# A change to a kernel

A Trainium2 kernel in Tile. Each change is traced through the code before it is run; then its result is given, and at the end why.

## The inputs

From the reference program:

~~~python
D_MODEL = 1024
BATCH = 1
SEQ = 512
DEPTH = 2
GRID_W = 64
CTX_LEN = 256
HEAD_DIM = 64
ROPE_THETA = 10000.0
Q_BLOCK = 128
EPS = 1e-6
B_WIDTH = D_MODEL // 4
B_GROUPS = 4
B_GROUP_DIM = B_WIDTH // B_GROUPS
POOL_WINDOWS = (2, 4, 8, 16)
A_WIDTH = D_MODEL - B_WIDTH
A_Q_HEADS = A_WIDTH // HEAD_DIM
A_KV_HEADS = A_Q_HEADS // 3
A_GROUP = A_Q_HEADS // A_KV_HEADS
A_KV_WIDTH = A_KV_HEADS * HEAD_DIM
A_IN_WIDTH = A_WIDTH + 2 * A_KV_WIDTH + B_WIDTH
D_CH = D_MODEL // 4
C_QK_DIM = HEAD_DIM
C_V_DIM = 2 * HEAD_DIM
C_WIDTH = D_MODEL - D_CH
C_HEADS = C_WIDTH // C_V_DIM
CONV_WIDTH = 31
C_IN_WIDTH = 3 * C_WIDTH + 2 * D_CH
FFN_HIDDEN = -(-8 * D_MODEL // (3 * 256)) * 256
ALPHA = (2.0 * DEPTH) ** 0.25
BETA = (8.0 * DEPTH) ** -0.25
F32 = jnp.float32
RET_HEADS = 4
RET_HEAD_DIM = D_MODEL // 2 // RET_HEADS
RET_VALUE_DIM = D_MODEL // 2 // RET_HEADS
RET_CHUNK = 128
RET_WIDTH = RET_HEADS * RET_VALUE_DIM
WIN_Q_HEADS = 8
WIN_KV_HEADS = 2
WINDOW = 128
N_GROUPS = 4
def setup_inputs(seed=0):
    out = dict(first_inputs(seed))
    for name, value in second_inputs(seed + 1).items():
        if name != "x":
            out[name + "_2"] = value
    return out
def setup_inputs(seed=0):
    import zlib
    import numpy as np
    out = dict(_drawn_inputs(seed))
    spreads = {}
    factors = {'ctx': 2.786,
     'ab_q_gain': 8.0,
     'ab_k_gain': 8.0,
     'ab_pool_scale': 7.62,
     'cd_lambda_q1': 3.876,
     'cd_lambda_k1': 8.0,
     'cd_lambda_q2': 8.0,
     'cd_lambda_k2': 8.0,
     'cd_subln_gain': 6.868,
     'cd_conv_b': 8.0,
     'cd_conv_ln_g': 8.0,
     'cd_conv_ln_b': 25.54,
     'ada_b': 3.278,
     'ret_gn_gain_2': 7.971,
     'sink_logit_2': 21.692,
     'router_coarse_b_2': 20.701,
     'router_fine_b_2': 7.745}
    for name, (base, spread) in spreads.items():
        noise = np.random.default_rng([zlib.crc32(name.encode()), seed]).standard_normal(out[name].shape)
        drawn = base * np.exp(spread * noise) if base else spread * noise
        out[name] = jnp.asarray(drawn.astype(out[name].dtype))
    for name, factor in factors.items():
        out[name] = (out[name] * factor).astype(out[name].dtype)
    return out
~~~

## The kernel

This version passes the check below. Parts that the changes do not touch are left out, as marked.

~~~python
import math
from contextlib import ExitStack
import numpy as np
import concourse.bass as bass
import concourse.tile as tile
from concourse import mybir
from concourse.bass import ds
from concourse._compat import with_exitstack
F32 = mybir.dt.float32
F32R = mybir.dt.float32r
BF16 = mybir.dt.bfloat16
I32 = mybir.dt.int32
AF = mybir.ActivationFunctionType
ALU = mybir.AluOpType
AX = mybir.AxisListType
PSUM = bass.MemoryType.PSUM
P = 128
D = 1024
KB = D // P
N_LAT, N_CTX = 512, 256
N_ALL = N_LAT + N_CTX
ALPHA = (2.0 * 2) ** 0.25
# ... lines 23 to 62 left out
        for n, t0, tiles in ((N_CTX, 0, 2), (N_LAT, 2, 4)):
# ... lines 64 to 93 left out
    def at(self, part, k, c0, n, nk=1):
# ... lines 95 to 102 left out
class Kern:
    PAGES, PAIRS = 29, 4
    def __init__(self, ctx, tc, I, out, dbg):
        self.ctx, self.tc, self.nc, self.I, self.out, self.dbg = ctx, tc, tc.nc, I, out, dbg or {}
        e = ctx.enter_context
        self.per = e(tc.tile_pool(reuse_waits="tile", name="per", bufs=1))
        self.rawp = e(tc.tile_pool(reuse_waits="tile", name="rawp", bufs=4))
        self.small = e(tc.tile_pool(reuse_waits="tile", name="small", bufs=4))
        self.half = e(tc.tile_pool(reuse_waits="tile", name="half", bufs=3))
        self.ring = e(tc.tile_pool(reuse_waits="tile", name="ring", bufs=self.PAIRS))
        self.arena = e(tc.tile_pool(reuse_waits="tile", name="arena", bufs=self.PAGES))
        self.ps = e(tc.tile_pool(reuse_waits="tile", name="ps", bufs=4, space=PSUM))
    def pt(self, name, shape, dt=F32):
        return self.per.tile(shape, dt, name=name, tag=name, bufs=1)
    def sm(self, shape, name, dt=F32, bufs=4):
        return self.small.tile(shape, dt, name=name, tag=name, bufs=bufs)
    def pg(self, shape, dt, name):
        return self.arena.tile(shape, dt, name=name, tag="pg")
    def hp(self, shape, name, dt=F32, ring="ha"):
        return self.half.tile(shape, dt, name=name, tag=ring, bufs=2 if ring == "ha" else 3)
    def rg(self, shape, dt, name, r):
        return self.ring.tile(shape, dt, name=name, tag=f"r{r}")
    def b1(self, name="b1"):
        return self.ps.tile([P, 512], F32, name=name, tag="b1", bufs=4)
    def b2(self, name="b2"):
        return self.ps.tile([P, 1024], F32, name=name, tag="b2", bufs=2)
    def raw(self, src, a, b, eng=None):
        t = self.rawp.tile([P, 2048], F32, name="raw", tag="raw")
        v = t[:, :a * b].rearrange("p (a b) -> p a b", a=a)
        (eng or self.nc.sync).dma_start(v, src)
        return v
    def bc_row(self, row_ap, n, name, scale=None):
# ... lines 135 to 147 left out
    def split(self, src, shape, name="w"):
        nc = self.nc
        hi, lo = self.rg(shape, F32R, name + "h", 0), self.rg(shape, F32R, name + "l", 1)
        nc.scalar.activation(hi, src, AF.Copy)
        nc.vector.tensor_sub(lo, src, hi.bitcast(F32))
        return hi, lo
# ... lines 154 to 158 left out
    def mm3(self, out, ah, al, bh, bl, start, stop):
        mm = self.nc.tensor.matmul
        mm(out, ah, bh, start=start, stop=False)
        mm(out, ah, bl, start=False, stop=False)
        mm(out, al, bh, start=False, stop=stop)
    def evac_hilo(self, hi, lo, ps, scale=None):
# ... lines 165 to 171 left out
    def put_cat(self, cat, k0, nk, c0, ps, scale=None):
# ... lines 173 to 181 left out
        nc, I = self.nc, self.I
# ... lines 183 to 187 left out
        self.ident = self.sq[:, 0, :]
# ... lines 189 to 192 left out
        ps = self.b1()
# ... lines 194 to 199 left out
        nc, I = self.nc, self.I
# ... lines 201 to 213 left out
        ps = self.b1()
# ... lines 215 to 229 left out
        nc, I = self.nc, self.I
# ... lines 231 to 257 left out
    def mod_cols(self, l, which, lc, lnkey, name):
# ... lines 259 to 266 left out
        else:
            lg = self.col(lnkey[0], lnkey[2]).rearrange("p (q j) -> p q j", q=2)
# ... lines 269 to 293 left out
        nc.scalar.activation(z, x, AF.Identity, bias=sd[:, 2:3], scale=sd[:, 1:2])
# ... lines 295 to 329 left out
    def proj_tile(self, parts, X, t0, n, name="pj"):
        ps = self.b1(name)
# ... lines 332 to 356 left out
    def ffn(self, l, X, tiles, first, x, g2, pre, tail):
        nc, I = self.nc, self.I
# ... lines 359 to 365 left out
        def gemm1(pr):
# ... lines 367 to 371 left out
            for c0, n in chunks:
                for j in range(2):
                    if j not in W:
                        W[j] = (self.split(rg[:, :, j * P:(j + 1) * P], [P, KB, P]),
                                self.split(ra[:, :, j * P:(j + 1) * P], [P, KB, P]))
                    if c0 >= N_CTX and H[1][j] is None:
                        H[1][j] = self.pg([P, 2, 512], F32R, "hl")
                    ps = self.b2("ag")
                    for o, (wh, wl) in ((512, W[j][0]), (0, W[j][1])):
                        for k in range(KB):
                            self.mm3(ps[:, o:o + n], wh[:, k, :], wl[:, k, :], X.at(0, k, c0, n), X.at(1, k, c0, n),
                                     k == 0, k == KB - 1)
# ... lines 384 to 387 left out
                    nc.scalar.activation(hh, sg[:, :n], AF.Copy)
                    nc.vector.tensor_sub(hpart(H, j, 1, c0, n), sg[:, :n], hh.bitcast(F32))
            return H
        def gemm2(pr, H, tail):
            rw = self.raw(w_out[pr * 256:(pr + 1) * 256, :].rearrange("(j p) f -> p j f", p=P), 2, D)
            wp = [self.split(rw[:, j, :].rearrange("p (a f) -> p a f", a=2), [P, 2, 512]) for j in range(2)]
            if pr == npair - 1:
                pre()
            for t in tiles:
                for o in range(2):
                    ps = self.b1("y")
                    for j in range(2):
                        self.mm3(ps, hpart(H, j, 0, t * P, P), hpart(H, j, 1, t * P, P), wp[j][0][:, o, :], wp[j][1][:, o, :],
# ... lines 401 to 416 left out
    def rope_pair(self, x, C, S, m, w):
        nc = self.nc
        g, h = x.shape[1], x.shape[2]
# ... lines 420 to 423 left out
        for a in range(m):
            for s in range(2):
                nc.gpsimd.tensor_mul(ov[:, :, :, a, s, :], xv[:, :, :, a, 1 - s, :],
                                     sv[:, :, a, s, :].unsqueeze(2).to_broadcast([P, g, h, w]))
        nc.vector.tensor_mul(t1, x, C.unsqueeze(2).to_broadcast([P, g, h, 2 * m * w]))
        nc.vector.tensor_add(x, t1, t2)
    def rms_heads(self, x, d, eng=None):
        nc = self.nc
        g = x.shape[1]
# ... lines 433 to 437 left out
        ss = self.sm([P, 2, 16], "ss")
        nc.vector.reduce_sum(ss[:, 0, :g], sq, axis=AX.X)
        nc.scalar.activation(ss[:, 0, :g], ss[:, 0, :g], AF.Sqrt, bias=self.eps[:, 0:1], scale=1.0 / d)
        nc.vector.reciprocal(ss[:, 1, :g], ss[:, 0, :g])
        nc.vector.tensor_mul(x, x, ss[:, 1, :g].unsqueeze(2).to_broadcast([P, g, d]))
    def flip(self, dst, srcs, eng):
        nc = self.nc
        ps = self.b1("fl")
        n = len(srcs) * P
        for j, s in enumerate(srcs):
            nc.tensor.transpose(ps[:, j * P:(j + 1) * P], s.bitcast(F32), self.ident)
        if eng == 0:
            nc.scalar.activation(dst, ps[:, :n], AF.Copy)
        else:
            nc.vector.tensor_copy(dst, ps[:, :n])
    def flip_rows(self, pr, s_n, PT, c0):
        nc = self.nc
        for a in range(0, s_n, 4):
            b = min(s_n, a + 4)
            tp = self.b1("pt")
            for s in range(a, b):
                nc.tensor.transpose(tp[:, (s - a) * P:(s - a + 1) * P], pr[:, s * P:(s + 1) * P], self.ident)
            src = tp[:, :(b - a) * P].rearrange("p (s q) -> p s q", q=P)
            if a == 0:
                nc.scalar.activation(PT[:, a:b, c0:c0 + P], src, AF.Copy)
            else:
                nc.vector.tensor_copy(PT[:, a:b, c0:c0 + P], src)
    def soft_exp(self, ps, n, scale):
        nc = self.nc
        nm = self.sm([P, 4], "nm")
        nc.vector.tensor_reduce(nm[:, 0:1], ps[:, :n], axis=AX.X, op=ALU.max, negate=True)
        if scale != 1.0:
            nc.vector.tensor_scalar(nm[:, 1:2], nm[:, 0:1], scale, None, op0=ALU.mult)
        b = nm[:, 1:2] if scale != 1.0 else nm[:, 0:1]
        pr = self.rg([P, 768], F32, "pr", 0)
        nc.scalar.activation(pr[:, :n], ps[:, :n], AF.Exp, bias=b, scale=scale, accum_out=nm[:, 2:3])
        nc.vector.reciprocal(nm[:, 3:4], nm[:, 2:3])
        return pr, nm
    def x_load(self, ts, src):
        self.x = {t: self.pg([P, D], F32, f"x{t}") for t in ts}
# ... lines 478 to 483 left out
        I = self.I
        return I["ctx"][0, t * P:(t + 1) * P, :] if t < 2 else I["x"][0, (t - 2) * P:(t - 1) * P, :]
    def start0(self):
        nc, tc = self.nc, self.tc
        steps = self.ada_start(0)
        x0 = [self.pg([P, D], F32, "x0") for t in range(6)]
        for t in range(6):
            nc.scalar.dma_start(x0[t], self.x_src(t))
        lat = [self.pg([P, 2, 512], F32, "xr") for _ in range(4)]
        cx = [self.pg([P, 4, 256], F32, "xr") for _ in range(2)]
        for t in range(6):
            for h in range(2):
                ps = self.b1("tr")
                for j in range(4):
                    k = 4 * h + j
                    nc.tensor.transpose(ps[:, j * P:(j + 1) * P], x0[t][:, k * P:(k + 1) * P], self.ident)
                if t < 2:
                    nc.scalar.activation(cx[h][:, :, t * P:(t + 1) * P], ps.rearrange("p (k f) -> p k f", k=4), AF.Copy)
                else:
                    for i in range(2):
                        nc.scalar.activation(lat[2 * h + i][:, :, (t - 2) * P:(t - 1) * P],
                                             ps[:, 256 * i:256 * i + 256].rearrange("p (k f) -> p k f", k=2), AF.Copy)
# ... lines 506 to 508 left out
        X = XT(self)
        for lc in (1, 0):
            G, B = GB[lc]
            c0, n = (0, 256) if lc else (256, 512)
            for k in range(KB):
                v = cx[k // 4][:, k % 4, :] if lc else lat[k // 2][:, k % 2, :]
                h = X.at(0, k, c0, n)
                nc.scalar.activation(h, v, AF.Identity, bias=B[:, k:k + 1], scale=G[:, k:k + 1])
                nc.vector.tensor_scalar(v, v, G[:, k:k + 1], B[:, k:k + 1], op0=ALU.mult, op1=ALU.add)
                nc.vector.tensor_sub(X.at(1, k, c0, n), v, h.bitcast(F32))
        return X, steps[8:]
    def layer0(self, X, extra):
        nc, I = self.nc, self.I
        extra = list(extra)
        RL = [self.pg([P, 4, 4, 64], F32, "RL") for _ in range(4)]
# ... lines 524 to 530 stand in the diff
        nc.gpsimd.tensor_scalar(gq, gq, 0.125, None, op0=ALU.mult)
        tab = self.pg([P, 2, 2, 4, 64], F32, "tab")
        for i, g in enumerate((gq, gk)):
            nc.gpsimd.tensor_mul(tab[:, i, 0], rope[:, :, 0:64], g.unsqueeze(1).to_broadcast([P, 4, 64]))
            for a in range(2):
                for s in range(2):
                    o = 32 * a + 16 * s
                    q = 32 * a + 16 * (1 - s)
                    nc.gpsimd.tensor_mul(tab[:, i, 1, :, o:o + 16], rope[:, :, 64 + o:80 + o],
                                         g[:, q:q + 16].unsqueeze(1).to_broadcast([P, 4, 16]))
        vu = [self.pg([P, 2, 512], F32, "vu") for _ in range(3)]
        def norm_rot(o):
            r = RC[o]
            self.rms_heads(r.rearrange("p t h d -> p (t h) d"), 64)
            for h0, nh, g in ((0, 8, gq),) if o == 0 else ((0, 4, gq), (4, 4, gk)):
                nc.vector.tensor_mul(r[:, :, h0:h0 + nh, :], r[:, :, h0:h0 + nh, :],
                                     g.unsqueeze(1).unsqueeze(1).to_broadcast([P, 2, nh, 64]))
# ... lines 548 to 550 left out
        def sink(o):
            def f(t, ps):
                if o == 2:
                    nc.scalar.activation(vu[t // 2][:, t % 2, :], ps, AF.Copy)
                    return
                if t < 2:
                    nc.scalar.activation(RC[o][:, t], ps.rearrange("p (h d) -> p h d", d=64), AF.Copy)
                    return
                for i in range(2):
                    nc.scalar.activation(RL[2 * o + i][:, t - 2], ps[:, 256 * i:256 * i + 256].rearrange("p (h d) -> p h d", d=64), AF.Copy)
# ... lines 561 to 574 left out
        for t0, nt in ((0, 2), (2, 4)):
# ... lines 576 to 580 left out
            for b in range(2):
                ps = self.b1("pool")
# ... lines 583 to 591 left out
                nc.scalar.activation(pl[:, :n], ps[:, :n], AF.Copy)
                ps = self.b1("mix")
                nc.tensor.matmul(ps[:, :n], wpool[:, b, :], pl[:, :n], start=True, stop=True)
                self.evac_hilo(cat.at(0, 6 + b, t0 * P, n), cat.at(1, 6 + b, t0 * P, n), ps[:, :n], scale=self.vs[:, b:b + 1])
        def halves(h):
            return (slice(0, 2), RC[h // 8][:, :, h % 8, :]), (slice(2, 6), RL[h // 4][:, :, h % 4, :])
        def flip_k(kv):
            kT = []
            ks = [self.rg([P, 6, 2, 64], F32R, "ks", 1) for _ in range(2)]
            for ts, r in halves(12 + kv):
                rk = r.unsqueeze(2).to_broadcast([P, ts.stop - ts.start, 2, 64])
                nc.scalar.activation(ks[0][:, ts], rk, AF.Copy)
# ... lines 604 to 610 left out
        def flip_q(h):
            qs = self.rg([P, 6, 2, 64], F32R, "qs", 1)
            for ts, r in halves(h):
                nc.scalar.activation(qs[:, ts, 0, :], r, AF.Copy)
# ... lines 615 to 619 left out
        def weigh(hp, t):
            n = (2 if t < 2 else 6) * P
            out = []
            for h in (2 * hp, 2 * hp + 1):
                ps = self.b2("sc")
# ... lines 625 to 633 left out
        def attend(hp, t, rows):
# ... lines 635 to 639 left out
            ps = self.b1("o")
# ... lines 641 to 649 left out
        for hp in range(6):
            for t in range(6):
                rows = weigh(hp, t)
                for _ in range(min(2, len(extra))):
                    extra.pop(0)()
# ... lines 655 to 663 left out
        while extra:
            extra.pop(0)()
# ... lines 666 to 671 left out
    def residual(self, tiles, gain, bias):
        gb, bb = self.bc_row(gain, D, "lng", ALPHA), self.bc_row(bias, D, "lnb", ALPHA)
        for t in tiles:
            self.affine(self.nc.gpsimd, self.x[t], self.x[t], gb, bb)
    def first(self):
        nc, I = self.nc, self.I
        X, steps = self.start0()
        tiles = range(6)
# ... lines 680 to 686 left out
        X = XT(self)
# ... lines 688 to 694 left out
        def pre():
# ... lines 696 to 704 left out
        self.ffn(0, X, tiles, ((0, N_CTX), (N_CTX, N_LAT)), x, [g2[c] for c in lc], pre, tail)
# ... lines 706 to 711 left out
        X = XT(self)
# ... lines 713 to 728 left out
    def layer1(self, X):
        nc, I = self.nc, self.I
# ... lines 731 to 740 left out
        def put_heads(dst, t, ps, scale=1.0):
# ... lines 742 to 789 left out
        def s_u(t, ps):
# ... lines 791 to 793 left out
            tp = self.b1("zt")
# ... lines 795 to 879 left out
        nc, I = self.nc, self.I
# ... lines 881 to 928 left out
    def decay(self):
        nc, I = self.nc, self.I
        a = I["ret_decay_logit_2"]
        x = self.sm([P, 8], "dlx", bufs=1)
        nc.gpsimd.dma_start(x, bass.AP(tensor=a.tensor, offset=a.offset, ap=[[0, P], [1, 8]]))
# ... lines 934 to 936 left out
        nc.scalar.activation(y, w, AF.Exp, scale=-1.0)
# ... lines 938 to 947 left out
        lg = self.sm([P, 8], "dlg", bufs=1)
# ... lines 949 to 962 left out
    def even(self, X):
        nc, I = self.nc, self.I
# ... lines 965 to 976 left out
        sl = I["sink_logit_2"]
        nc.gpsimd.dma_start(sink, bass.AP(tensor=sl.tensor, offset=sl.offset, ap=[[0, P], [1, 8]]))
# ... lines 979 to 982 left out
        def s_qb(t, ps):
            for i in range(2):
                nc.scalar.activation(QB[i][:, t - 2], ps[:, 256 * i:256 * i + 256].rearrange("p (h d) -> p h d", d=64), AF.Copy,
                                     scale=0.125)
                if t == 5:
                    self.rope_pair(QB[i], rope[1][:, :, 0:64], rope[1][:, :, 64:128], 1, 32)
        def s_a(dst, scale):
            def f(t, ps):
# ... lines 991 to 995 left out
                tp = self.b1("tr")
# ... lines 997 to 1032 left out
        def window(t, qT, kT):
# ... lines 1034 to 1038 left out
            for h in range(8):
# ... lines 1040 to 1052 left out
                nc.vector.reduce_max(nm[:, 0, h:h + 1], ps[:, :n], axis=AX.X)
# ... lines 1054 to 1060 left out
            for pair in range(4):
                PT = self.pg([P, 2, 3, P], F32, "wPT")
                for i in range(2):
                    h = 2 * pair + i
                    nc.vector.tensor_scalar(prs[h], prs[h], nm[:, 4, h:h + 1], None, op0=ALU.mult)
                    tp = self.b1("wt")
                    for s in range(nb):
                        nc.tensor.transpose(tp[:, s * P:(s + 1) * P], prs[h][:, s * P:(s + 1) * P], self.ident)
                    if i:
                        nc.vector.tensor_copy(PT[:, i, :nb, :], tp[:, :n].rearrange("p (s q) -> p s q", q=P))
                    else:
                        nc.scalar.activation(PT[:, i, :nb, :], tp[:, :n].rearrange("p (s q) -> p s q", q=P), AF.Copy)
                ps = self.b1("wo")
# ... lines 1074 to 1081 left out
        kaT = [self.pg([P, 2, 512], F32, "kaT") for _ in range(2)]
# ... lines 1083 to 1090 left out
        va = [self.pg([P, 2, 512], F32, "va") for _ in range(2)]
        self.proj(w_in, 1024, 512, X, lat, s_v)
        gng = self.bc_row(I["ret_gn_gain_2"][0:1], 512, "gng")
        ga = [self.pg([P, 2, 512], F32, "ga") for _ in range(2)]
        self.proj(w_in, 1536, 512, X, lat, s_g)
        Y = [self.pg([P, 2, 4, P], F32, "Y") for _ in range(2)]
        for h in range(4):
            AT = [self.pg([P, 2, 512], F32, "AT") for _ in range(2)]
            for jb in range(4):
                ps = self.b1("rs")
                nc.tensor.matmul(ps, kaT[h // 2][:, h % 2, jb * P:(jb + 1) * P], qaT[h // 2][:, h % 2, :], start=True, stop=True)
                nc.vector.tensor_mul(AT[jb // 2][:, jb % 2, :], ps, E[h][:, 384 - P * jb:896 - P * jb])
            ps = self.b1("ry")
# ... lines 1104 to 1107 left out
            mv = self.sm([P, 4, 2], "gmv")
            for t in range(4):
                st = self.sm([P, 6], "gst")
                nc.vector.bn_stats(st, ps[:, t * P:(t + 1) * P])
                nc.vector.bn_aggr(mv[:, t, :], st)
            sd = self.sm([P, 2, 4], "gsd")
# ... lines 1114 to 1118 left out
        for t in range(4):
            y = Y[t // 2][:, t % 2]
            nc.vector.tensor_mul(y, y, ga[t // 2][:, t % 2, :].rearrange("p (h d) -> p h d", d=P))
            tp = self.b1("yt")
            for h in range(4):
                nc.tensor.transpose(tp[:, h * P:(h + 1) * P], y[:, h, :], self.ident)
            self.put_cat(cat, 0, 4, N_CTX + t * P, tp.rearrange("p (h d) -> p h d", d=P))
        return cat
    def dft_consts(self):
        I = self.I
        u = self.raw(I["c_dft_s"].rearrange("(k p) f -> p k f", p=P), 4, 512)
        s = [self.split_pg(u[:, 2 * i:2 * i + 2, :], [P, 2, 512], "dft") for i in range(2)]
        u = self.raw(I["c_dft_d"].rearrange("(k p) f -> p k f", p=P), 2, 512)
        return s, self.split_pg(u, [P, 2, 512], "dft")
    def fourier(self, xs, consts):
        nc = self.nc
        cs_, (dh, dl) = consts
        G, B = self.col("ln2_gain_2", 0), self.sm([P, 2, KB], "dc", bufs=1)
        nc.vector.tensor_scalar(B[:, 0], self.col("ln2_bias_2", 0), math.sqrt(512.0), None, op0=ALU.mult)
        X = XT(self)
        for g in range(4):
            ah, al = self.pg([P, 2, 512], F32R, "ah"), self.pg([P, 2, 512], F32R, "al")
            for b in range(2):
                f0 = (2 * g + b) * P
                ps = self.b1("f1")
                for t in range(4):
                    sh, sl = cs_[t // 2]
                    self.mm3(ps, xs[t][0][:, f0:f0 + P], xs[t][1][:, f0:f0 + P], sh[:, t % 2, :], sl[:, t % 2, :], t == 0, t == 3)
# ... lines 1147 to 1149 left out
                nc.vector.tensor_scalar(v, ps[:, 0:1], G[:, k:k + 1], B[:, 0, k:k + 1], op0=ALU.mult, op1=ALU.add)
                nc.scalar.activation(h0, v, AF.Copy)
                nc.vector.tensor_sub(al[:, b, 0:1], v, h0.bitcast(F32))
            for b in range(2):
                k = 2 * g + b
                cs, sn = slice(b * P, (b + 1) * P), slice(256 + b * P, 256 + (b + 1) * P)
                pq = self.b2("f2")
                for j in range(2):
                    self.mm3(pq[:, 0:258], dh[:, j, cs], dl[:, j, cs], ah[:, j, 0:258], al[:, j, 0:258], j == 0, j == 1)
                for j in range(2):
                    self.mm3(pq[:, 512:768], dh[:, j, sn], dl[:, j, sn], ah[:, j, 256:512], al[:, j, 256:512], j == 0, j == 1)
                q = self.hp([P, 256], "fq")
                nc.scalar.activation(q, pq[:, 512:768], AF.Copy)
# ... lines 1163 to 1167 left out
                nc.scalar.activation(h, y, AF.Copy)
                nc.gpsimd.tensor_sub(X.at(1, k, N_CTX, N_LAT), y, h.bitcast(F32))
        return X
    def moe_consts(self):
        nc = self.nc
        def io(name, shape, pattern, base, cm, dt=F32):
            t = self.pt(name, shape, dt)
            nc.gpsimd.iota(t, pattern=pattern, base=base, channel_multiplier=cm, allow_small_or_imprecise_dtypes=True)
# ... lines 1176 to 1179 left out
        self.pidx = io("pidx", [P, 1], [[0, 1]], 0, 1)
        self.tm = io("tm", [P, 4, 32], [[1, 4], [0, 32]], -32, 0)
        self.trib = self.pt("trib", [P, 2, P], BF16)
        nc.vector.tensor_copy(self.trib[:, 0, :], self.sq[:, 1, :])
        nc.vector.memset(self.trib[:, 1, :], 1.0)
    def mix_out(self, l, w, cat):
        I, x, nc = self.I, self.x, self.nc
        self.xTf = [self.pg([P, 2, 512], F32, "xTf") for _ in range(4)]
        self.xg = self.tc.dram_tile([N_LAT, D], F32, name=f"xg{l}")
        G, B = self.col("ln1_gain_2", l), self.col("ln1_bias_2", l)
        gb = self.bc_row(I["ln1_gain_2"][l:l + 1], D, "lng")
        bb = self.bc_row(I["ln1_bias_2"][l:l + 1], D, "lnb")
        wr = self.pg([P, KB + 1, 36], F32, "wr")
        nc.scalar.dma_start(wr[:, 0:KB, 0:4], I["router_coarse_w_2"][l].rearrange("(k p) e -> p k e", p=P))
        nc.scalar.dma_start(wr[:, 0:KB, 4:36], I["router_fine_w_2"][l].rearrange("(k p) e -> p k e", p=P))
        for nm, c0, n in (("router_coarse_b_2", 0, 4), ("router_fine_b_2", 4, 32)):
            a = I[nm][l:l + 1]
# ... lines 1197 to 1202 stand in the diff
                ps = self.b1("tr")
                for j in range(4):
                    nc.tensor.transpose(ps[:, j * P:(j + 1) * P], z[:, (4 * h + j) * P:(4 * h + j + 1) * P], self.ident)
                for j in range(4):
                    k = 4 * h + j
                    dst, src = self.xTf[k // 2][:, k % 2, (t - 2) * P:(t - 1) * P], ps[:, j * P:(j + 1) * P]
                    if h:
# ... lines 1210 to 1231 stand in the diff
        def sc(i, n):
            return scr[:, i, :4 * n].rearrange("p (t e) -> p t e", t=4)
        L, FM, oh0, oh1, M, T2 = (sc(i, 36 if i == 0 else 32) for i in range(6))
        C, F = L[:, :, 0:4], L[:, :, 4:36]
        def b4(a, n):
            return a.unsqueeze(2).to_broadcast([P, 4, n])
        def first_max(oh, src, m, n, w):
            nc.vector.reduce_max(m, src, axis=AX.X)
            nc.vector.tensor_tensor(oh, src, b4(m, n), op=ALU.is_equal)
            nc.vector.tensor_mul(oh, oh, w.unsqueeze(1).to_broadcast([P, 4, n]))
            v = self.sm([P, 4], "fm")
            nc.vector.reduce_max(v, oh, axis=AX.X)
            nc.vector.tensor_tensor(oh, oh, b4(v, n), op=ALU.is_equal)
        ohg, cm, ec = tl([P, 4, 4], "ohg"), tl([P, 4], "cm"), tl([P, 4, 4], "ec")
        first_max(ohg, C, cm, 4, self.wt[:, 0:4])
        pen = tl([P, 4, 4], "pen")
        nc.vector.tensor_scalar(pen, ohg, -1.0, 1.0e30, op0=ALU.add, op1=ALU.mult)
        F4, M4 = F.rearrange("p t (g e) -> p t g e", g=4), FM.rearrange("p t (g e) -> p t g e", g=4)
        nc.vector.tensor_tensor(M4, F4, ohg.unsqueeze(3).to_broadcast([P, 4, 4, 8]), op=ALU.mult)
        nc.vector.tensor_tensor(M4, M4, pen.unsqueeze(3).to_broadcast([P, 4, 4, 8]), op=ALU.add)
        m1, m2 = tl([P, 4], "m1"), tl([P, 4], "m2")
        first_max(oh0, FM, m1, 32, self.wt)
        nc.vector.scalar_tensor_tensor(FM, oh0, -3.0e30, FM, op0=ALU.mult, op1=ALU.add)
        first_max(oh1, FM, m2, 32, self.wt)
        nc.vector.tensor_add(M, oh0, oh1)
        Mb = tl([P, 4, 32], "Mb", BF16)
        nc.vector.tensor_copy(Mb, M)
        ps = self.b1("cnt")
        for t in range(4):
            for u in range(t + 1):
                nc.tensor.matmul(ps[:, t * 32:(t + 1) * 32], self.trib[:, 0 if u == t else 1, :], Mb[:, u, :],
                                 start=(u == 0), stop=(u == t))
        for t in range(4):
            nc.tensor.matmul(ps[:, 128:160], self.trib[:, 1, :], Mb[:, t, :], start=(t == 0), stop=(t == 3))
        nc.vector.scalar_tensor_tensor(T2.rearrange("p t e -> p (t e)"), ps[:, 0:128], 1.0, M.rearrange("p t e -> p (t e)"),
                                       op0=ALU.add, op1=ALU.mult)
        nc.vector.tensor_scalar(self.posm, T2, -1.0, None, op0=ALU.add)
# ... lines 1269 to 1277 stand in the diff
        nc.vector.reduce_sum(pg, ec, axis=AX.X)
        nc.vector.reciprocal(pg, pg)
        g = tl([P, 4, 4], "g")
        nc.vector.tensor_sub(g[:, 0], m2, m1)
        nc.scalar.activation(g[:, 1], g[:, 0], AF.Exp)
        nc.vector.tensor_scalar(g[:, 0], g[:, 1], 1.0, None, op0=ALU.add)
        nc.vector.reciprocal(g[:, 0], g[:, 0])
        nc.vector.tensor_mul(g[:, 2], g[:, 0], pg)
        nc.vector.tensor_mul(g[:, 3], g[:, 1], g[:, 2])
        nc.vector.tensor_mul(oh0, oh0, b4(g[:, 2], 32))
# ... lines 1288 to 1297 stand in the diff
            return self.small.tile(shape, dt, name=name, tag=name, bufs=1)
        va = tl([P, 3, 32], "va")
        for i in range(3):
            nc.vector.tensor_scalar(va[:, i, :], cnt, float(P * (i + 1)), None, op0=ALU.is_gt)
        no = tl([P, 1], "no")
        nc.vector.reduce_sum(no, va, axis=AX.XY)
        nc.vector.tensor_mul(va, va, self.cand)
        top, e8, c8, t8 = tl([P, 8], "top"), tl([P, 8], "e8"), tl([P, 8], "c8"), tl([P, 8], "t8")
        nc.vector.max(top, va.rearrange("p a b -> p (a b)"))
        nc.vector.tensor_scalar(e8, top, -1.0, 1000.0, op0=ALU.mult, op1=ALU.add)
        nc.vector.tensor_scalar(c8, e8, 32.0, None, op0=ALU.is_ge)
        nc.vector.tensor_scalar(t8, e8, 64.0, None, op0=ALU.is_ge)
        nc.vector.tensor_add(c8, c8, t8)
        nc.vector.scalar_tensor_tensor(e8, c8, -32.0, e8, op0=ALU.mult, op1=ALU.add)
# ... lines 1312 to 1318 stand in the diff
            pe, inf = self.posm[:, :, e:e + 1], self.info[:, :, e, :]
# ... lines 1320 to 1365 stand in the diff
        nc.vector.tensor_mul(h.rearrange("p k f -> p f k"), sg.rearrange("p (f k) -> p f k", k=4),
                             pgu[:, 512:1024].rearrange("p (f k) -> p f k", k=4))
        tp = self.b1("ht")
        for j in range(4):
            nc.tensor.transpose(tp[:, j * P:(j + 1) * P], h[:, j, :], self.ident)
# ... lines 1371 to 1390 stand in the diff
        x = self.x
# ... lines 1392 to 1403 stand in the diff
            ev = nc.values_load(self.tabi[0:1, 0, ds(i, 1)], min_val=0, max_val=31,
                                skip_runtime_bounds_check_because="an entry of the list of valid chunks")
            off = self.sm([P, 1], "off", bufs=1)
            nc.vector.tensor_copy(off, self.tabf[:, ds(i, 1)])
            slot = self.slots(ev, XE[2], off)
            self.expert_down(l, yb, ev, slot, self.expert_up(l, ev, slot))
        sc, hid = [], {}
        for e in range(N_EXP + 1):
# ... lines 1412 to 1420 stand in the diff
            if e == N_EXP - 3:
                late()
        ys = {}
        for t in range(4):
            ys[t] = [self.pg([P, D], F32, "ys") for _ in range(2)]
            for k in range(2):
                (nc.sync if k else nc.scalar).dma_start(ys[t][k], yb[k * N_LAT + t * P:k * N_LAT + (t + 1) * P, :])
        for t in range(4):
            xt = x[t + 2]
            for k in range(2):
                self.wide(lambda e, c: e.tensor_add(xt[:, c], xt[:, c], ys[t][k][:, c]))
            done(t, self.ln_z(xt, 1))
    def wide(self, op):
        op(self.nc.vector, slice(0, 704))
        op(self.nc.gpsimd, slice(704, D))
    def second(self, X):
        nc, I = self.nc, self.I
# ... lines 1438 to 1443 left out
        def done0(t, z):
            xs[t] = self.split_pg(z, [P, D], "fx")
            x[t + 2] = z
        self.moe(0, lambda: st.update(dft=self.dft_consts()), done0)
        X = self.fourier(xs, st["dft"])
# ... lines 1449 to 1451 left out
        def rows():
            st["g"] = self.bc_row(I["ln2_gain_2"][1:2], D, "lng")
            st["b"] = self.bc_row(I["ln2_bias_2"][1:2], D, "lnb")
# ... lines 1455 to 1459 left out
def whole(k):
    k.consts()
    k.second(k.first())
# ... lines 1463 to 1465 left out
_OUT = ((1, N_LAT, D), "float32")
_NAMES = [
# ... lines 1468 to 1472 left out
    "router_coarse_b_2", "router_fine_w_2", "router_fine_b_2", "expert_w_gate_2", "expert_w_up_2", "expert_w_down_2",
]
def kernel(**inputs):
# ... lines 1476 to 1481 left out
    for name, a in given.items():
        arrays[f"in_{name}_dram"] = a
        aps[name] = nc.dram_tensor(f"in_{name}_dram", a.shape, mybir.dt.from_np(a.dtype), kind="ExternalInput").ap()
# ... lines 1485 to 1488 left out
~~~

## The check

Each version is built for the chip and then run in the instruction-level simulator with its race detector on. The run must end, and the outputs must be finite and agree with the reference within bounds. A version can fail by a data race, a semaphore race, a deadlock, NaN or inf, wrong values, a read of memory that it has not written, or a refusal by the build. The simulator fills memory that was never written with NaN and refuses most reads of bytes that still belong to an earlier tile. Tile gives a tile its slot at its first write; tiles of one tag take their slots in the order in which the code first writes them, while other ready work may be reordered; a deadlock over slots is found when the kernel is built.

## Change 1, to the kernel above

~~~diff
--- before.py
+++ after.py
@@ -524,7 +524,8 @@
         RC = [self.pg([P, 2, 8, 64], F32, "RC") for _ in range(2)]
         rope = self.pg([P, 4, 128], F32, "rope")
         nc.gpsimd.dma_start(rope, I["c_rope"][:, :, 0:128])
-        gq, gk = self.sm([P, 64], "gq", bufs=1), self.sm([P, 64], "gk", bufs=1)
+        gqk = self.pg([P, 2, 64], F32, "gqk")
+        gq, gk = gqk[:, 0, :], gqk[:, 1, :]
         for g, nm in ((gq, "ab_q_gain"), (gk, "ab_k_gain")):
             a = I[nm]
             nc.gpsimd.dma_start(g, bass.AP(tensor=a.tensor, offset=a.offset, ap=[[0, P], [1, 64]]))
@@ -1197,6 +1198,12 @@
             nc.scalar.dma_start(wr[:, KB, c0:c0 + n], bass.AP(tensor=a.tensor, offset=a.offset, ap=[[0, P], [1, n]]))
         self.scr = self.pg([P, 7, 144], F32, "scr")
         logits = self.scr[:, 0, :].rearrange("p (t e) -> p t e", t=4)
+        def logit(t):
+            ps = self.b2("lg")
+            for k in range(KB):
+                nc.tensor.matmul(ps[:, 0:36], self.xTf[k // 2][:, k % 2, (t - 2) * P:(t - 1) * P], wr[:, k, :],
+                                 start=(k == 0), stop=(k == KB - 1))
+            nc.vector.tensor_add(logits[:, t - 2, :], ps[:, 0:36], wr[:, KB, :])
         def after(t):
             z = self.ln_z(x[t], 1)
             for h in range(2):
@@ -1210,22 +1217,18 @@
                         nc.scalar.activation(dst, src, AF.Identity, bias=B[:, k:k + 1], scale=G[:, k:k + 1])
                     else:
                         nc.vector.tensor_scalar(dst, src, G[:, k:k + 1], B[:, k:k + 1], op0=ALU.mult, op1=ALU.add)
-            ps = self.b2("lg")
-            for k in range(KB):
-                nc.tensor.matmul(ps[:, 0:36], self.xTf[k // 2][:, k % 2, (t - 2) * P:(t - 1) * P], wr[:, k, :],
-                                 start=(k == 0), stop=(k == KB - 1))
-            nc.vector.tensor_add(logits[:, t - 2, :], ps[:, 0:36], wr[:, KB, :])
+            if t > 2:
+                logit(t - 1)
             self.affine(nc.vector if t == 5 else nc.gpsimd, x[t], z, gb, bb)
-            xp = self.pg([P, KB, P], F32, "xp")
-            nc.scalar.activation(xp, x[t].rearrange("p (f k) -> p k f", k=KB), AF.Copy)
-            nc.scalar.dma_start(self.xg[(t - 2) * P:(t - 1) * P, :], xp.rearrange("p k f -> p (k f)"))
+            nc.sync.dma_start(self.xg[(t - 2) * P:(t - 1) * P, :], x[t])
         self.out_proj(w, cat, range(2, 6), x, None, after)
+        logit(5)
     def route(self, l):
         nc, I = self.nc, self.I
         def tl(shape, name, dt=F32):
             return self.small.tile(shape, dt, name=name, tag=name, bufs=1)
         self.posm = tl([P, 4, 32], "posm")
-        self.info = tl([P, 4, 32, 6], "info", BF16)
+        self.info, self.gates = tl([P, 4, 32, 3], "info", BF16), tl([P, 4, 32, 3], "gates", BF16)
         self.tabf = tl([P, 8], "tabf")
         self.tabi = tl([1, 2, 8], "tabi", I32)
         scr = self.scr
@@ -1269,9 +1272,18 @@
         cnt = tl([P, 32], "cntb")
         nc.vector.tensor_copy(cnt, ps[:, 128:160])
         nc.vector.tensor_mul(T2, M, self.tm)
-        nc.vector.tensor_copy(self.info[:, :, :, 5], T2)
+        nc.vector.tensor_copy(self.info[:, :, :, 2], T2)
         nc.vector.scalar_tensor_tensor(self.info[:, :, :, 0], oh1, 4.0, T2, op0=ALU.mult, op1=ALU.add)
         nc.vector.tensor_scalar(self.info[:, :, :, 1], M, self.pidx, None, op0=ALU.mult)
+        self.gate_src = C, cm, ec, m1, m2, oh0, oh1
+        return cnt
+    def gate_parts(self):
+        nc = self.nc
+        C, cm, ec, m1, m2, oh0, oh1 = self.gate_src
+        def tl(shape, name):
+            return self.small.tile(shape, F32, name=name, tag=name, bufs=1)
+        def b4(a, n):
+            return a.unsqueeze(2).to_broadcast([P, 4, n])
         nc.vector.tensor_tensor(ec, C, b4(cm, 4), op=ALU.subtract)
         nc.scalar.activation(ec, ec, AF.Exp)
         pg = tl([P, 4], "pg")
@@ -1288,10 +1300,9 @@
         nc.vector.tensor_mul(oh1, oh1, b4(g[:, 3], 32))
         nc.vector.tensor_add(oh0, oh0, oh1)
         for i in range(3):
-            nc.vector.tensor_copy(self.info[:, :, :, 2 + i], oh0)
+            nc.vector.tensor_copy(self.gates[:, :, :, i], oh0)
             if i < 2:
-                nc.vector.tensor_sub(oh0, oh0, self.info[:, :, :, 2 + i])
-        return cnt
+                nc.vector.tensor_sub(oh0, oh0, self.gates[:, :, :, i])
     def overflow_table(self, cnt):
         nc = self.nc
         def tl(shape, name, dt=F32):
@@ -1312,7 +1323,7 @@
         nc.vector.tensor_scalar(self.tabf, c8, 128.0, 128.0, op0=ALU.mult, op1=ALU.add)
         nc.vector.tensor_copy(self.tabi[:, 0, :], e8[0:1])
         nc.vector.tensor_copy(self.tabi[:, 1, :], no[0:1].to_broadcast([1, 8]))
-    def slots(self, e, xe, off=None):
+    def slots(self, e, xe, off=None, gated=True):
         nc = self.nc
         sel = self.sm([P, 4, P], "sele", BF16, bufs=2)
         if off is None:
@@ -1320,46 +1331,70 @@
         else:
             pe = self.sm([P, 4, 1], "pe", bufs=1)
             nc.vector.tensor_scalar(pe, self.posm[:, :, ds(e, 1)], off, None, op0=ALU.subtract)
-            inf = self.sm([P, 4, 6], "inf", BF16, bufs=1)
+            inf = self.sm([P, 4, 3], "inf", BF16, bufs=1)
             nc.vector.tensor_copy(inf, self.info[:, :, ds(e, 1), :].rearrange("p t o c -> p t (o c)"))
         for t in range(4):
             nc.vector.tensor_scalar(sel[:, t, :], self.iota_s, pe[:, t, :], None, op0=ALU.is_equal)
         ps = self.b1("inf")
         for t in range(4):
-            nc.tensor.matmul(ps[:, 0:6], sel[:, t, :], inf[:, t, :], start=(t == 0), stop=(t == 3))
-        iv = self.sm([P, 10], "iv")
-        nc.vector.tensor_copy(iv[:, 0:6], ps[:, 0:6])
-        nc.vector.scalar_tensor_tensor(iv[:, 6:7], iv[:, 5:6], 128.0, iv[:, 1:2], op0=ALU.mult, op1=ALU.add)
-        nc.vector.scalar_tensor_tensor(iv[:, 7:8], iv[:, 0:1], 128.0, iv[:, 1:2], op0=ALU.mult, op1=ALU.add)
-        nc.vector.tensor_scalar(iv[:, 8:9], iv[:, 6:7], 0.0, self.pidx, op0=ALU.is_ge, op1=ALU.mult)
+            nc.tensor.matmul(ps[:, 0:3], sel[:, t, :], inf[:, t, :], start=(t == 0), stop=(t == 3))
+        iv = self.sm([P, 6], "iv")
+        nc.vector.tensor_copy(iv[:, 0:3], ps[:, 0:3])
+        nc.vector.scalar_tensor_tensor(iv[:, 3:4], iv[:, 2:3], 128.0, iv[:, 1:2], op0=ALU.mult, op1=ALU.add)
+        nc.vector.scalar_tensor_tensor(iv[:, 4:5], iv[:, 0:1], 128.0, iv[:, 1:2], op0=ALU.mult, op1=ALU.add)
+        nc.vector.tensor_scalar(iv[:, 5:6], iv[:, 3:4], 0.0, self.pidx, op0=ALU.is_ge, op1=ALU.mult)
         idx = self.sm([P, 2], "idx", I32)
-        nc.vector.tensor_scalar(idx, iv[:, 6:8], 4096.0, iv[:, 8:9], op0=ALU.add, op1=ALU.add)
-        nc.vector.reduce_sum(iv[:, 9:10], iv[:, 2:5], axis=AX.X)
+        nc.vector.tensor_scalar(idx, iv[:, 3:5], 4096.0, iv[:, 5:6], op0=ALU.add, op1=ALU.add)
         nc.gpsimd.indirect_dma_start(out=xe, out_offset=None, in_=self.xg[:, :],
                                      in_offset=bass.IndirectOffsetOnAxis(ap=idx[:, 0:1], axis=0),
                                      bounds_check=N_LAT - 1, oob_is_err=False)
-        return xe, idx, iv[:, 9:10]
-    def units(self, name, l, e, k):
+        return xe, idx, self.gate(e, sel) if gated else sel
+    def gate(self, e, sel):
+        nc = self.nc
+        gat = self.gates[:, :, e, :] if isinstance(e, int) else self.sm([P, 4, 3], "gat", BF16, bufs=1)
+        if not isinstance(e, int):
+            nc.vector.tensor_copy(gat, self.gates[:, :, ds(e, 1), :].rearrange("p t o c -> p t (o c)"))
+        ps = self.b1("gat")
+        for t in range(4):
+            nc.tensor.matmul(ps[:, 0:3], sel[:, t, :], gat[:, t, :], start=(t == 0), stop=(t == 3))
+        g = self.sm([P, 1], "gate")
+        nc.vector.reduce_sum(g, ps[:, 0:3], axis=AX.X)
+        return g
+    def quarters(self, name, l, e, pre=None):
+        k = 4 if name == "expert_w_down_2" else 8
         es = slice(e, e + 1) if isinstance(e, int) else ds(e, 1)
-        w = self.I[name][l, es].rearrange("o (p k) f -> p (o k) f", p=P)
-        return [self.raw(w[:, u * k // 2:(u + 1) * k // 2, :], k // 2, 4096 // k) for u in range(2)]
-    def expert_up(self, l, e, slot):
-        nc = self.nc
-        xe = slot[0]
+        w = self.I[name][l, es].rearrange("o (p k) f -> p (o k f)", p=P)
+        for q in range(4):
+            if pre:
+                yield pre[name][q]
+                continue
+            if q % 2 == 0:
+                r = self.raw(w[:, q * 1024:(q + 2) * 1024].rearrange("p (a f) -> p a f", a=2), 2, 1024)
+            yield r[:, q % 2, :]
+    def preload(self, l):
+        pre = {}
+        for name in ("expert_w_gate_2", "expert_w_up_2", "expert_w_down_2"):
+            w = self.I[name][l, 0:1].rearrange("o (p k) f -> p (o k f)", p=P)
+            pre[name] = [self.pg([P, D], F32, "pre") for _ in range(4)]
+            for q in range(4):
+                self.nc.sync.dma_start(pre[name][q], w[:, q * 1024:(q + 1) * 1024])
+        return pre
+    def expert_up(self, l, e, slot, pre=None):
+        nc = self.nc
+        xk = slot[0].rearrange("p (f k) -> p k f", k=KB)
         xh, xl = self.pg([P, KB, P], F32R, "xeh"), self.pg([P, KB, P], F32R, "xel")
         for h in range(2):
             tp = self.b1("xt")
             for j in range(4):
-                nc.tensor.transpose(tp[:, j * P:(j + 1) * P], xe[:, (4 * h + j) * P:(4 * h + j + 1) * P], self.ident)
+                nc.tensor.transpose(tp[:, j * P:(j + 1) * P], xk[:, 4 * h + j, :], self.ident)
             self.evac_hilo(xh[:, 4 * h:4 * h + 4, :], xl[:, 4 * h:4 * h + 4, :], tp.rearrange("p (k s) -> p k s", k=4))
         pgu = self.b2("gu")
         for o, name in ((0, "expert_w_gate_2"), (512, "expert_w_up_2")):
-            for u, r in enumerate(self.units(name, l, e, 8)):
-                for s in range(2):
-                    wh, wl = self.split(r[:, 2 * s:2 * s + 2, :], [P, 2, 512])
-                    for j in range(2):
-                        k = 4 * u + 2 * s + j
-                        self.mm3(pgu[:, o:o + 512], xh[:, k, :], xl[:, k, :], wh[:, j, :], wl[:, j, :], k == 0, k == KB - 1)
+            for q, r in enumerate(self.quarters(name, l, e, pre)):
+                wh, wl = self.split(r.rearrange("p (j f) -> p j f", j=2), [P, 2, 512])
+                for j in range(2):
+                    k = 2 * q + j
+                    self.mm3(pgu[:, o:o + 512], xh[:, k, :], xl[:, k, :], wh[:, j, :], wl[:, j, :], k == 0, k == KB - 1)
         h = self.hp([P, 4, P], "h", ring="hb")
         sg = self.hp([P, 512], "sg")
         nc.scalar.activation(sg, pgu[:, 0:512], AF.Silu)
@@ -1371,20 +1406,17 @@
         hl = self.pg([P, 2, 4, P], F32R, "htl")
         self.evac_hilo(hl[:, 0], hl[:, 1], tp.rearrange("p (j s) -> p j s", j=4))
         return hl
-    def expert_down(self, l, yb, e, slot, hl):
-        nc = self.nc
-        xe, idx, gate = slot
+    def expert_down(self, l, yb, e, slot, hl, pre=None):
+        nc = self.nc
         pd = [self.b1("dn"), self.b1("dn")]
-        for u, r in enumerate(self.units("expert_w_down_2", l, e, 4)):
-            for j in range(2):
-                wh, wl = self.split(r[:, j, :].rearrange("p (a f) -> p a f", a=2), [P, 2, 512])
-                k = 2 * u + j
-                for o in range(2):
-                    self.mm3(pd[o], hl[:, 0, k, :], hl[:, 1, k, :], wh[:, o, :], wl[:, o, :], k == 0, k == 3)
+        for k, r in enumerate(self.quarters("expert_w_down_2", l, e, pre)):
+            wh, wl = self.split(r.rearrange("p (a f) -> p a f", a=2), [P, 2, 512])
+            for o in range(2):
+                self.mm3(pd[o], hl[:, 0, k, :], hl[:, 1, k, :], wh[:, o, :], wl[:, o, :], k == 0, k == 3)
         y = self.pg([P, D], F32, "y")
         for o in range(2):
-            nc.scalar.activation(y[:, o * 512:(o + 1) * 512], pd[o], AF.Identity, scale=gate)
-        return nc.gpsimd.indirect_dma_start(out=yb[:, :], out_offset=bass.IndirectOffsetOnAxis(ap=idx[:, 1:2], axis=0),
+            nc.scalar.activation(y[:, o * 512:(o + 1) * 512], pd[o], AF.Identity, scale=slot[2])
+        return nc.gpsimd.indirect_dma_start(out=yb[:, :], out_offset=bass.IndirectOffsetOnAxis(ap=slot[1][:, 1:2], axis=0),
                                             in_=y, in_offset=None, bounds_check=2 * N_LAT - 1, oob_is_err=False)
     def moe(self, l, late, done):
         nc, tc = self.nc, self.tc
@@ -1392,12 +1424,13 @@
         XE = [self.pg([P, D], F32, "XE") for _ in range(3)]
         for b in XE:
             nc.gpsimd.memset(b, 0.0)
-        for t in range(2, 6):
-            nc.gpsimd.tensor_scalar(x[t], x[t], ALPHA, None, op0=ALU.mult)
+        pre = self.preload(l)
         cnt = self.route(l)
         yb = tc.dram_tile([2 * N_LAT, D], F32, name=f"yb{l}")
-        sl = [self.slots(e, XE[e % 3]) for e in range(2)]
+        sl = [self.slots(e, XE[e], gated=False) for e in range(2)]
         self.overflow_table(cnt)
+        self.gate_parts()
+        sl = [(xe, idx, self.gate(e, sel)) for e, (xe, idx, sel) in enumerate(sl)]
         n = nc.values_load(self.tabi[0:1, 1, 0:1], min_val=0, max_val=7,
                            skip_runtime_bounds_check_because="chunks past the first hold over 128 of 1024 slots each")
         with tc.For_i(0, n) as i:
@@ -1412,9 +1445,11 @@
             if e + 2 < N_EXP:
                 sl.append(self.slots(e + 2, XE[(e + 2) % 3]))
             if e < N_EXP:
-                hid[e] = self.expert_up(l, e, sl[e])
+                hid[e] = self.expert_up(l, e, sl[e], None if e else pre)
+            if 2 <= e < 6:
+                nc.scalar.activation(x[e], x[e], AF.Copy, scale=ALPHA)
             if e > 0:
-                s = self.expert_down(l, yb, e - 1, sl[e - 1], hid.pop(e - 1))
+                s = self.expert_down(l, yb, e - 1, sl[e - 1], hid.pop(e - 1), None if e > 1 else pre)
                 for o in sc:
                     tc.declare_no_dep(s.ins, o.ins, reason="each slot has a row of its own")
                 sc.append(s)
~~~

### Trace

1. The diff, hunk by hunk.
   - layer0: `gq`, `gk` move from two `small` tiles to one arena page `gqk`.
   - mix_out: `logit(t)` is a closure run one tile late; `xp` goes, and `x[t]` is stored to `xg` unpermuted on the sync queue.
   - route: `info` is cut to 3 columns, `gates` is new, and the gate arithmetic moves to `gate_parts`.
   - slots and gate: `iv` shrinks to 6 columns, and the gate gets its own matmul (`b1`) and tile.
   - quarters and preload: weights come in [P,1024] pieces; expert 0's come from 12 arena pages.
   - expert_up and expert_down: a strided view of `xe`, new loops, `slot[2]` as scale.
   - moe: preload, the order of `slots`/`gate_parts`/`gate`, ALPHA scaling moved into the expert loop.

2. `gqk` holds 2*64 fp32 in a 4 KiB page. Both rows are written by `nc.gpsimd.dma_start(g, ...)` before `nc.gpsimd.tensor_scalar(gq, gq, 0.125, ...)` and before `tab` and `norm_rot` read them. Does one more page starve layer0? RL 4, RC 2, rope 1, gqk 1, tab 1 and vu 3 make 12. X spans 768 columns × 8 blocks × 4 B × 2 parts = 48 KiB, so 12 pages: 24 of 29. A `cat` of equal size replaces X, since X's last projection reads need nothing from `cat`. `gqk` leaves after `norm_rot`, before attention's pages. Lines 561-574 are left out; nothing printed makes a cycle.

3. `logit`: t=2 calls none, t=3 calls `logit(2)`, t=4 `logit(3)`, t=5 `logit(4)`, and after `out_proj` comes `logit(5)`. Each reads xTf columns `(t-2)*P:(t-1)*P`, filled by the same `after(t)`. All four logits rows are written before `route` reads `L`. The `start=(k == 0)` matmul opens its own b2 tile, so no other open group shares its banks.

4. Permutation. Before, `xg` column k*128+f held x[f*8+k]. Now column f*8+k holds it, and `slot[0].rearrange("p (f k) -> p k f", k=KB)` picks the same elements with step 8. The partition stays dim 0, so the step runs along the row, which the Trainium skill's SBUF page allows. After the transpose, partition f of block k is x[f*8+k], matching weight row p*8+k. The store reads `x[t]` after `self.affine(...)` writes it, an edge Tile draws.

5. ALPHA. `nc.scalar.activation(x[e], x[e], AF.Copy, scale=ALPHA)` runs for e=2,3,4,5, exactly the keys once scaled by gpsimd. Could the `xg` store see scaled data? The store precedes it in the trace, so the in-place write waits on that read. The final `xt + ys` follows the loop. `AF.Copy` with a scale already stands in `s_qb`.

6. Info columns. Column 0 is `oh1*4+T2`, column 1 `M*pidx`, column 2 `T2`. Then iv3 = (t-32)*128+p, iv4 = the same plus 512 for the second choice, iv5 = `(iv3>=0)*pidx`. For a filled slot with t=1, p=5: iv3 = -3963, iv5 = 0, idx = 133 and 133 or 645. For an empty slot iv3 = 0 and idx = 4096+p, dropped by both bounds checks. `iv[:, 3:5]` are the right two columns.

7. Gates. `gate_src` carries `C, cm, ec, m1, m2, oh0, oh1`; the moved body also uses `pg`, `g`, `tl`, `b4`, all defined in it. `C`, `oh0`, `oh1` live in `scr`; between `route` and `gate_parts` run `slots` and `overflow_table`, and neither writes `scr` in the printed lines. `info` was filled from unscaled `oh1` and `M` beforehand. All three `gates` columns are written before the first `gate`. The PSUM sum of three columns equals the old reduction, in fp32.

8. Slots of small tags. `sele` has 2 buffers: `slots(0)` and `slots(1)` hold both until their `gate` calls. `overflow_table` and `gate_parts` need no `sele`, and the next one is in the overflow loop, after both gates. At trip e, `gate` tiles for e-1, e, e+1, e+2 are live: four of four. For e=2 the fifth, for expert 4, needs expert 0's, last read by `expert_down(0)` at e=1, traced earlier. `idx` has the same span. In the overflow loop only three are live.

9. Register path: `isinstance(e, int)` is false for `ev`, so `gat` is copied with `ds(e, 1)`, as `inf` is. Shapes [P,4,3] match. `slot[2]` is a [P,1] fp32 tile, legal as a per-partition scale.

10. Weights. Gate is [1024,512]: p=128, k=8, so (k f) is 4096, and quarter q holds k=2q, 2q+1; `k = 2 * q + j` agrees. Down is [512,1024]: k=4, quarter q is k=q, split in halves of 512. Merging the size-1 `o` repeats what `"p (o k) f"` did. `raw` loads at q=0 and q=2, and q=1, 3 take the other half. Flags start at k=0 and stop at 7 or 3. Expert 0 takes `pre` in `expert_up` at e=0 and in `expert_down` at e=1.

11. Does preload deadlock the arena? Long-lived in moe: x 4, XE 3, pre 12, scr 1 = 20. The overflow loop adds xeh, xel, htl, y: 24 of 29. Before that, wr 1 and xTf 4 also count, 25, and they free after the logits, which precede `pre` in the trace. `cat` and `z` pages end with `out_proj`, whose reads do not wait on `pre`. At e=0 scr is gone: 19+3 = 22. Expert 0's gate and up pages leave after its splits; down's leave at e=1. The 6 dft pages come at N_EXP-3, and ys takes 8 after that.

12. The sync queue: the four stores and 12 preloads stand in trace order before any expert `raw`, and each waits only on earlier work. `small` loses 512 B of gq/gk and gains a few small tiles, so space does not grow materially. PSUM tags keep 4 b1 banks and 2×2 b2 banks; `gat` is short-lived, and `expert_down` holds two b1.

13. Nothing found stays open. The riskiest new access is expert 0's preloaded pages across the overflow loop, closed by the count of 24 of 29 and the reads `yield pre[name][q]` at e=0 and e=1. The strided `xk` is closed by step 4. The forecast is that the version passes, with residual doubt on the arena lines left out.

Verdict before the run: it passes the check (chance of passing: 84 in 100).

### Result

The version passed the check.

## Why change 1 passed

A near version deadlocked:

~~~text
DeadlockException: Deadlock detected!
Tile raw_17250 (needed by I-17188, BassTileLoopBlock from kernel.py::1435) is waiting for a slot of tag 'raw' (without tag= or offset=, a tile's tag is its name) of pool 'rawp' (bufs=4); only 2 of that tag's slots are held (by raw_17169, raw_17171), but this control-flow block can't start until as many are free as its body uses.
If the tiles on a line above must be live at the same time, raise bufs= for their tag or give some of them another tag.
  line 1520, in kernel: with tile.TileContext(nc) as tc:
~~~

From that version to this one (the hunks that bear on the fault; 4 others are left out):

~~~diff
--- before.py
+++ after.py
@@ -1361,14 +1361,23 @@
         nc.vector.reduce_sum(g, ps[:, 0:3], axis=AX.X)
         return g
-    def unit(self, name, l, e, k, u):
+    def quarters(self, name, l, e, pre=None):
+        k = 4 if name == "expert_w_down_2" else 8
         es = slice(e, e + 1) if isinstance(e, int) else ds(e, 1)
-        w = self.I[name][l, es].rearrange("o (p k) f -> p (o k) f", p=P)
-        return self.raw(w[:, u * k // 2:(u + 1) * k // 2, :], k // 2, 4096 // k)
+        w = self.I[name][l, es].rearrange("o (p k) f -> p (o k f)", p=P)
+        for q in range(4):
+            if pre:
+                yield pre[name][q]
+                continue
+            if q % 2 == 0:
+                r = self.raw(w[:, q * 1024:(q + 2) * 1024].rearrange("p (a f) -> p a f", a=2), 2, 1024)
+            yield r[:, q % 2, :]
     def preload(self, l):
-        r = {("expert_w_gate_2", 1): None, ("expert_w_up_2", 0): None}
-        g = self.unit("expert_w_gate_2", l, 0, 8, 0)
-        for name, u in r:
-            r[name, u] = self.unit(name, l, 0, 8, u)
-        return r, [self.split(g[:, 2 * s:2 * s + 2, :], [P, 2, 512]) for s in range(2)]
+        pre = {}
+        for name in ("expert_w_gate_2", "expert_w_up_2", "expert_w_down_2"):
+            w = self.I[name][l, 0:1].rearrange("o (p k) f -> p (o k f)", p=P)
+            pre[name] = [self.pg([P, D], F32, "pre") for _ in range(4)]
+            for q in range(4):
+                self.nc.sync.dma_start(pre[name][q], w[:, q * 1024:(q + 1) * 1024])
+        return pre
     def expert_up(self, l, e, slot, pre=None):
         nc = self.nc
@@ -1382,13 +1391,9 @@
         pgu = self.b2("gu")
         for o, name in ((0, "expert_w_gate_2"), (512, "expert_w_up_2")):
-            for u in range(2):
-                first = pre and o + u == 0
-                if not first:
-                    r = pre and pre[0].get((name, u)) or self.unit(name, l, e, 8, u)
-                for s in range(2):
-                    wh, wl = pre[1][s] if first else self.split(r[:, 2 * s:2 * s + 2, :], [P, 2, 512])
-                    for j in range(2):
-                        k = 4 * u + 2 * s + j
-                        self.mm3(pgu[:, o:o + 512], xh[:, k, :], xl[:, k, :], wh[:, j, :], wl[:, j, :], k == 0, k == KB - 1)
+            for q, r in enumerate(self.quarters(name, l, e, pre)):
+                wh, wl = self.split(r.rearrange("p (j f) -> p j f", j=2), [P, 2, 512])
+                for j in range(2):
+                    k = 2 * q + j
+                    self.mm3(pgu[:, o:o + 512], xh[:, k, :], xl[:, k, :], wh[:, j, :], wl[:, j, :], k == 0, k == KB - 1)
         h = self.hp([P, 4, P], "h", ring="hb")
         sg = self.hp([P, 512], "sg")
@@ -1425,10 +1425,11 @@
         for b in XE:
             nc.gpsimd.memset(b, 0.0)
+        pre = self.preload(l)
         cnt = self.route(l)
         yb = tc.dram_tile([2 * N_LAT, D], F32, name=f"yb{l}")
-        sl = [self.slots(e, XE[e % 3]) for e in range(2)]
+        sl = [self.slots(e, XE[e], gated=False) for e in range(2)]
         self.overflow_table(cnt)
         self.gate_parts()
-        pre = self.preload(l)
+        sl = [(xe, idx, self.gate(e, sel)) for e, (xe, idx, sel) in enumerate(sl)]
         n = nc.values_load(self.tabi[0:1, 1, 0:1], min_val=0, max_val=7,
                            skip_runtime_bounds_check_because="chunks past the first hold over 128 of 1024 slots each")
~~~

The easiest place to break was weights held across `with tc.For_i(0, n) as i:`. The message gives the rule: a control-flow block "can't start until as many are free as its body uses".

In the near version `preload` called `self.unit(...)`, so its loads were `raw` tiles of `rawp` (bufs=4). The copy `g` was already split. The two kept in `r` waited for `expert_up` of expert 0, which the code writes after the loop. The message names raw_17169 and raw_17171 as holders; likely these two. The loop's own `expert_up` and `expert_down` make six `raw` calls per trip (two each for gate, up and down), so the body likely wants all 4 slots. Two were free, and the holders could be read only after the loop: a cycle.

Here `pre[name] = [self.pg([P, D], F32, "pre") for _ in range(4)]` puts the preload in the arena, and `yield pre[name][q]` reads it there. No preloaded `raw` tile is held at the loop.

The arena then carries the risk. Printed holders at the loop are `x` 4, `XE` 3 and `pre` 12, 19 of 29. The body writes `xeh`, `xel`, `htl` and `y`, four pages, and ten are free.

On a chip. No chip run of this version is shown, and a pass in the simulator leaves that open.

The trace in hindsight. The forecast was right. Step 11 decided it by counting pages held over the overflow loop. One count there is false: "scr 1 = 20" and then "24 of 29". The last printed readers of `scr` are in `gate_parts`, written before the loop, so the loop has 19 held plus 4, or 23. Step 13 repeats the 24. The conclusion stands.

The trace did not ask whether a `raw` tile was held over the loop, nor apply to tag `raw` the rule that a block needs its slots free before it starts, though step 11 in effect did so for the arena's pages; the near version failed there.

Steps 2 and 11 rested partly on left-out lines (`XT`, lines of layer0, `split_pg`). The pass settles their doubt about the arena.

To carry over. When loads are moved ahead of a Tile loop but read after it, count for each tag the slots held at the loop's entry and check that the rest cover what the loop's body uses.
